# A change to a kernel

A Trainium2 kernel in Tile. Each change is traced through the code before it is run; then its result is given, and at the end why.

## The inputs

From the reference program:

~~~python
D_MODEL = 1024
BATCH = 1
SEQ = 2048
DEPTH = 1
DEC_BATCH = 1
DEC_SEQ = 64
PAST_LEN = 4096
CHUNK = 64
D_MIX = D_MODEL
D_DELTA = D_MIX // 2
D_POOL = D_MIX - D_DELTA
N_DHEADS = 4
HEAD_DIM = D_DELTA // N_DHEADS
D_QKV = 3 * D_DELTA
CONV_W = 4
POOL_WINDOWS = (2, 4, 8, 16)
N_POOL_GROUPS = len(POOL_WINDOWS)
POOL_GROUP = D_POOL // N_POOL_GROUPS
POOL_HIST = max(POOL_WINDOWS) - 1
D_IN = D_QKV + D_DELTA + 2 * N_DHEADS + D_POOL
D_FF = -(-8 * D_MODEL // (3 * 256)) * 256
EPS = 1e-6
kernel_name = "hybrid_gdn_pool_stream_step"
_drawn_inputs = setup_inputs
def setup_inputs(seed: int = 0) -> dict:
    key = jax.random.key(seed)
    ks = jax.random.split(key, 24)
    nrm = lambda k, shape, s: jax.random.normal(k, shape, jnp.float32) * s
    dt = jnp.exp(jax.random.uniform(ks[8], (DEPTH, N_DHEADS), jnp.float32, np.log(1e-3), np.log(0.1)))
    return {
        "x_prompt": nrm(ks[0], (BATCH, SEQ, D_MODEL), 1.0),
        "x_sample": nrm(ks[1], (DEC_BATCH, DEC_SEQ, D_MODEL), 1.0),
        "state_conv": nrm(ks[2], (DEPTH, DEC_BATCH, CONV_W - 1, D_QKV), 1.0),
        "state_delta": nrm(ks[3], (DEPTH, DEC_BATCH, N_DHEADS, HEAD_DIM, HEAD_DIM), 0.3),
        "state_pool": nrm(ks[4], (DEPTH, DEC_BATCH, POOL_HIST, D_POOL), 1.0),
        "norm1_w": 1.0 + nrm(ks[5], (DEPTH, D_MODEL), 0.05),
        "w_in": nrm(ks[6], (DEPTH, D_MODEL, D_IN), D_MODEL ** -0.5),
        "conv_w": nrm(ks[7], (DEPTH, CONV_W, D_QKV), CONV_W ** -0.5),
        "a_log": jnp.log(jax.random.uniform(ks[9], (DEPTH, N_DHEADS), jnp.float32, 1.0, 16.0)),
        "dt_bias": dt + jnp.log(-jnp.expm1(-dt)),
        "onorm_w": 1.0 + nrm(ks[10], (DEPTH, HEAD_DIM), 0.05),
        "pool_w": nrm(ks[11], (DEPTH, N_POOL_GROUPS, POOL_GROUP, POOL_GROUP), POOL_GROUP ** -0.5),
        "pool_scale": 1.0 + nrm(ks[12], (DEPTH, D_POOL), 0.1),
        "w_out": nrm(ks[13], (DEPTH, D_MIX, D_MODEL), D_MIX ** -0.5),
        "norm2_w": 1.0 + nrm(ks[14], (DEPTH, D_MODEL), 0.05),
        "w_gate": nrm(ks[15], (DEPTH, D_MODEL, D_FF), D_MODEL ** -0.5),
        "w_up": nrm(ks[16], (DEPTH, D_MODEL, D_FF), D_MODEL ** -0.5),
        "w_down": nrm(ks[17], (DEPTH, D_FF, D_MODEL), D_FF ** -0.5),
        "normf_w": 1.0 + nrm(ks[18], (D_MODEL,), 0.05),
    }
def setup_inputs(seed=0):
    import zlib
    import numpy as np
    out = dict(_drawn_inputs(seed))
    spreads = {}
    factors = {'onorm_w': 2.68}
    for name, (base, spread) in spreads.items():
        noise = np.random.default_rng([zlib.crc32(name.encode()), seed]).standard_normal(out[name].shape)
        drawn = base * np.exp(spread * noise) if base else spread * noise
        out[name] = __import__('jax').numpy.asarray(drawn.astype(out[name].dtype))
    for name, factor in factors.items():
        out[name] = (out[name] * factor).astype(out[name].dtype)
    return out
~~~

## The kernel

This version passes the check below. Parts that the changes do not touch are left out, as marked.

~~~python
import collections
import heapq
from contextlib import ExitStack
import concourse.bass as bass
import concourse.tile as tile
from concourse import mybir
from concourse._compat import with_exitstack
F16 = mybir.dt.float16
BF16 = mybir.dt.bfloat16
F32 = mybir.dt.float32
F32R = mybir.dt.float32r
AF = mybir.ActivationFunctionType
# ... lines 13 to 15 left out
P = 128
D = 1024
KT = D // P
SEQ = 2048
DEC = 64
NTOK = SEQ + DEC
C = 128
NF = 22
EPS = 1e-6
NH = 4
WIN = (2, 4, 8, 16)
HP = 15
PB = (512, 512, 512, 512)
NB = tuple(n + (DEC if j == 0 else 0) for j, n in enumerate(PB))
T0 = tuple(sum(NB[:j]) for j in range(len(NB)))
NBLK = len(PB)
MB = max(NB)
SO = PB[0] + 3
PSO = PB[0] + HP
# ... lines 35 to 38 left out
PX = PB[0] + 2 * HP + DEC
# ... lines 40 to 47 left out
class Machine:
# ... lines 49 to 51 left out
        self.nc, self.ops, self.seen, self.boost, self.n = nc, [], {}, 0, 0
# ... lines 53 to 56 left out
        self.wire = 0.0
# ... lines 58 to 61 left out
    def span(ap):
        size = mybir.dt.size(ap.dtype)
# ... lines 64 to 66 left out
        if ap.space == DRAM:
            W = t.shape[-1]
# ... lines 69 to 72 left out
        W = pat[0][0]
        row, lo = divmod(off, W)
# ... lines 75 to 81 left out
    def note(self, eng, name, args, kw):
# ... lines 83 to 87 left out
        first = "out" if "out" in kw else 0
# ... lines 89 to 110 left out
    def tile(self, name, tag, bufs, early, behind):
        self.tiles[name] = [tag, False, 0, 0.0, early]
        if behind:
            self.slots.setdefault(tag, [])
            self.later[tag] = bufs
        else:
            self.slots.setdefault(tag, [0.0] * bufs)
        self.queue.setdefault(tag, collections.deque()).append(name)
# ... lines 119 to 139 left out
        ps = any(x.space == PSUM for x in ins + [out])
# ... lines 141 to 248 left out
    def pick(self, ready, t):
        others = sorted(x for x in ready if x[2].kind != "r")
        if others:
            first = others[0]
            held = self.last == "r" and len(others) < len(ready) and t < min(x[2].ready + HOLD[x[0] >= 0] for x in others)
            if held:
                first = min(x for x in ready if x[2].kind == "r")
            ready.remove(first)
            heapq.heapify(ready)
            return first[2]
        return heapq.heappop(ready)[2]
    def run(self, op, t):
        op.start = t
        if op.eng == "tensor":
# ... lines 263 to 265 left out
            elif kind == "r":
                if op.ready <= free:
                    op.start = max(op.ready, free - (0.028 if self.last == "h" else 0.081))
                op.occ, op.lat = op.occ + 0.087, op.lat + 0.087
            elif self.last == "h":
                op.occ, op.lat = op.occ + 0.054, op.lat + 0.054
            else:
                op.occ, op.lat = op.occ + 0.02, op.lat + 0.02
            self.at, self.last = op.start, kind
# ... lines 275 to 281 stand in the diff
                other = "gpsimd" if op.eng == "vector" else "vector"
                more = min(max(self.busy[other] - t, 0.0), op.occ)
                op.occ, op.lat = op.occ + more, op.lat + more
                self.busy[op.eng] = t + op.occ
            self.free[op.eng] = t + op.occ
    def done(self, p, q):
        if p.eng == q.eng and p.eng != "sync":
            return p.start + (0.0 if p.eng == "tensor" else p.lat + self.OWN[p.eng] if id(p) in q.reads else p.occ)
# ... lines 290 to 292 left out
class Engine:
    def __init__(self, machine, eng):
        self.machine, self.eng = machine, eng
    def __getattr__(self, name):
        return lambda *args, **kw: self.machine.note(self.eng, name, args, kw)
class Pool:
    def __init__(self, machine, pool, early=False, behind=False):
        self.machine, self.pool, self.early, self.behind = machine, pool, early, behind
    def tile(self, shape, dtype, tag, name=None, bufs=1):
        t = self.pool.tile(shape, dtype, tag=tag, name=name, bufs=bufs)
        self.machine.tile(t.tensor.name, (id(self.pool), tag), bufs, self.early, self.behind)
        return t
@with_exitstack
def hybrid_kernel(ctx, tc, a, o):
    nc = machine = Machine(tc.nc)
    act = nc.scalar.activation
    tt = nc.vector.tensor_tensor
# ... lines 310 to 315 left out
    def mm(out, lhsT, rhs, start, stop, **kw):
        nc.tensor.matmul(out, lhsT, rhs, start=start, stop=stop, **kw)
        n = 1
        for d in out.shape[1:]:
            n *= d
        cost(n, rhs.dtype)
# ... lines 322 to 325 left out
        def __init__(self, gen, after=0.0, hot=False):
# ... lines 327 to 363 left out
    def pool(name, where=ctx, early=False, behind=False, **kw):
        return Pool(machine, where.enter_context(tc.tile_pool(name=name, bufs=1, **kw)), early, behind)
    cpool, wpool, opool = pool("cpool"), pool("wpool"), pool("opool")
# ... lines 367 to 371 left out
    cp1, gp = pool("cp1", p1, True), pool("gp", p1, True)
    x2d = dpool.tile([KT, P, NTOK], F32, tag="x2d", name="x2d")
    wpd = dpool.tile([KT, P, 512], F32, tag="wpd", name="wpd")
    od = dpool.tile([KT, P, PB[-2]], F32, tag="od", name="od")
    wsd = {"win": dpool.tile([21, 2, P, 1024], F32, tag="wnd", name="wnd"),
           "wout": dpool.tile([KT, 2, P, 1024], F32, tag="wod", name="wod")}
    gsd = {nm: dpool.tile([NF, P, 1024], F32, tag=f"g{nm}", name=f"g{nm}") for nm in KEEP}
    hpd = dpool.tile([NB2, 7, 4, P, N2], F32, tag="hpd", name="hpd")
    def psmm(name):
        if banks:
            banks.append(banks.pop(0))
        tag, n = banks[-1] if banks else ("mm", PSM)
        return psp.tile([P, 512], F32, tag=tag, name=name, bufs=n)
    psg = psmm
    def bank(i, name):
# ... lines 387 to 400 stand in the diff
    nc.vector.memset(onec, 1.0)
    qeps = cpool.tile([P, 1], F32, tag="qeps", name="qeps")
# ... lines 403 to 408 stand in the diff
        win = [("win", m) for m in range(21)]
        at = 5 + 4 * OUT_AFTER
        if j < NBLK - 1:
            plan += win[:at] + ([("wout", m) for m in range(KT)] if j else []) + win[at:]
        else:
            plan += win[:9] + win[17:] + win[9:17]
    plan += [("wout", m, i) for i in range(2) for m in range(KT)]
# ... lines 416 to 428 left out
    for op in order:
        if op[0] == "gu":
            plan.append(("gu", op[2]))
        else:
            plan += [("dn", m, *groups[op[2]]) for m in range(KT)] * len(halves(*op[1:])) if plain(*op[1:]) else [
                ("ds", m, *groups[op[2]]) for m in range(KT // 2)]
# ... lines 435 to 438 left out
    def wtiles(nm, second=False):
# ... lines 440 to 446 left out
    def prep():
        key = plan[state["at"]]
        state["at"] += 1
        if key in stored and key[0] != "gu":
            parts = []
            for i in range(2):
                t = wtiles(f"p{i}")[1]()
                nc.sync.dma_start(out=flat(t), in_=wsd[key[0]][key[1], i])
                parts.append(t)
        elif key[0] in ("win", "wout"):
            parts = []
            for i in range(2):
                raw, t = (f() for f in wtiles(f"p{i}"))
                src = a[key[0]][key[1]][:, 512 * i : 512 * i + 512]
                nc.sync.dma_start(out=raw, in_=wpd[key[1]] if key[0] == "wout" and i else src)
                if key == ("win", 0):
                    r3, h3, l3 = (x.rearrange("p (k c) -> p k c", c=P) for x in (raw, t[:, 0], t[:, 1]))
                    nc.gpsimd.memset(l3[:, :, 64:].bitcast(F32), 0.0)
                    nc.scalar.copy(l3[:, :, :64], r3[:, :, :64])
                    nc.scalar.copy(h3[:, :, :64], r3[:, :, :64])
                    tt(h3[:, :, 64:], r3[:, :, 64:], l3[:, :, :64].bitcast(F32), ALU.subtract)
                else:
                    wsplit(t, raw)
                parts.append(t)
            if len(key) == 2:
                due.append((key, [(wsd[key[0]][key[1], i], t) for i, t in enumerate(parts)]))
        elif key[0] == "dn":
            _, m, f0, G = key
            raw, parts = (f() for f in wtiles("d", m % 2 == 0))
            nc.sync.dma_start(out=raw[:, : G * P], in_=a["wd"][m][:, f0 * P : (f0 + G) * P])
            wsplit(parts, raw, G * P, nc.vector)
        elif key[0] == "ds":
            parts = prep_down(*key[1:])
        else:
            parts = prep_strassen(key)
        ready.append((key, parts))
        while due and due[0][0] != key:
            k, done = due.pop(0)
            for dst, t in done:
                nc.sync.dma_start(out=dst, in_=flat(t))
            stored.add(k)
# ... lines 488 to 503 left out
        for nm, src in (("11", "11"), ("S1", "21"), ("22", "22"), ("12", "12")):
            get(nm, src)
        for nm in ("S3", "S2", "S4"):
# ... lines 507 to 512 left out
        for i, nm in enumerate(FW):
# ... lines 514 to 517 left out
    def prep_down(m, f0, G):
# ... lines 519 to 530 left out
        for i, (nms, raw) in enumerate(((("11", "12"), top), (("S3", "S1"), s31), (("S2", "S4"), s24), (("22",), low[:, right]))):
            part = wtiles(f"d{nms[0]}", i % 2 == 1)[1]()
# ... lines 533 to 541 left out
    def weights(*key):
        weights_ahead()
        k, hl = ready.pop(0)
        assert k == key, (k, key)
        return hl
    def dense(ps, w, acts, lo, n, at=lambda k: (k // 4, k % 4), first=True, last=True):
# ... lines 548 to 555 left out
        ps = psg(nm)[:, :N2]
# ... lines 557 to 562 left out
    def split(dst, sl, src):
        nc.scalar.copy(dst[:, 0, sl], src)
        tt(dst[:, 1, sl], src, dst[:, 0, sl].bitcast(F32), ALU.subtract)
    class Block:
        def __init__(self, j):
# ... lines 568 to 570 left out
            self.kept = j == NBLK - 2
            self.nch = self.PB // C
            self.subs = S0 if self.dec else ((0, self.NB),)
            def segs(sample):
                if not self.dec:
                    return [(0, 0, self.PB, 0)]
                cut = S0[1][0]
                return [(0, 0, cut, 0), (1, 0, self.PB - cut, cut), (1, self.PB - cut, DEC, sample)]
            self.segs, self.psegs = segs(SO), segs(PSO)
            self.YW = SO + DEC if self.dec else self.PB
            self.PW = HP + (PSO + DEC if self.dec else self.PB)
    def stream_x(src, nm, t0, tag="xs"):
# ... lines 583 to 587 left out
    def rstd_pe(tag, r, src, subs, pool, ttag, tbufs):
        for lo, n in subs:
            rs = r[:, lo : lo + n]
            ps = psg(f"rp{tag}{lo}")
            for k in range(KT):
                sq = pool.tile([P, n], F32, tag=ttag, name=f"sq{k}{tag}{lo}", bufs=tbufs)
                act(sq[:, :n], src(k, lo, n), AF.Square)
                mm(ps[:, :n], ones, sq[:, :n], start=k == 0, stop=k == KT - 1)
# ... lines 596 to 601 stand in the diff
            for k in range(KT):
                x = src(k, lo, n)
                if k == 0:
                    act(rs, x, AF.Square)
                else:
                    sq = pool.tile([P, n], F32, tag=ttag, name=f"sq{k}{tag}{lo}", bufs=tbufs)
                    act(sq[:, :n], x, AF.Square)
                    eng.tensor_tensor(out=rs, in0=rs, in1=sq[:, :n], op=ALU.add)
# ... lines 610 to 616 stand in the diff
        nc.scalar.copy(four[:, :, 0, sl], src)
        tt(four[:, :, 1, sl], src, four[:, :, 0, sl].bitcast(F32), ALU.subtract)
    from_x0 = lambda k, lo, n: x0[k // 4][:, k % 4, lo : lo + n]
    def norm_stats(B):
        if B.j == 1:
            B.r = wpool.tile([P, 512], F32, tag="xc", name="rn1", bufs=XBUFS["xc"])
        else:
            B.r = cpool.tile([P, TB2], F32, tag="r", name=f"rn{B.j}")
        if B.j == 0:
            for _ in rstd_pe("n1_0", B.r, from_x0, S0, gp, "ext", 4):
                pass
        else:
            Chain(rstd(f"n1_{B.j}", B.r, stream_x(a["xT"], "xa", B.t0), [(0, B.NB)], gp, "ext", 4, nc.gpsimd))
    def norm_apply(B):
        hh = [bp.tile([P, 4, 2, MB], F32R, tag=f"h{i}", name=f"h{i}_{B.j}") for i in range(2)]
        B.h = [(k, hh[k // 4][:, k % 4]) for k in range(KT)]
        src = stream_x(a["xT"], "xb", B.t0)
        machine.boost = BOOST
        for lo, n in S0 if B.j == 0 else [(0, B.NB)]:
            sl = slice(lo, lo + n)
            for k in range(KT):
                w, h = n1w[:, k : k + 1], B.h[k][1]
                if B.j == 0:
                    t = from_x0(k, lo, n)
                    act(h[:, 0, sl], t, AF.Copy, scale=w)
                    stt(h[:, 1, sl], t, w, h[:, 0, sl].bitcast(F32), ALU.mult, ALU.subtract)
                else:
# ... lines 644 to 653 stand in the diff
            lo = B.subs[p][0] + b
            tt(dst, pp[p][:, b : b + n], B.r[:, lo : lo + n], ALU.mult)
        else:
            nc.scalar.copy(dst, pp[p][:, b : b + n])
    def project(B, *ms):
        ws = [weights("win", m) for m in ms]
        out = [[bank("ok"[i], f"pp{m}_{i}") if m == B.j == 0 else psmm(f"pp{B.j}_{m}_{lo}")
                for i, (lo, n) in enumerate(B.subs)] for m in ms]
        for ks in (range(4), range(4, KT)) if len(ms) > 1 else (range(KT),):
            for m, w, pss in zip(ms, ws, out):
# ... lines 664 to 667 left out
        return out if len(ms) > 1 else out[0]
    def one_k(B, m, w, ps, k, sl):
        t, c = B.h[k][1], slice(k % 4 * P, k % 4 * P + P)
        if m:
            for q, (wi, ai) in enumerate(((0, 0), (0, 1), (1, 0))):
                mm(ps, w[:, wi, c], t[:, ai, sl], start=k == 0 and q == 0, stop=k == KT - 1 and q == 2)
        else:
            cross = (ps, w[:, 1, c], t[:, 1, sl], False, False)
            both = (ps, w[:, 0, c], t[:, 0, sl], k == 0, k == KT - 1)
            for x in (both, cross) if k == 0 else (cross, both):
                mm(*x)
    B = Block(0)
# ... lines 680 to 685 left out
    for nm, w in CONSTS:
# ... lines 687 to 694 left out
    schist = names["sconv"].rearrange("p (m t) -> p m t", t=3)
    sphist = names["spool"].rearrange("p (m t) -> p m t", t=HP)
# ... lines 697 to 708 left out
    negm = cp1.tile([P, P], BF16, tag="negm", name="negm")
    nc.vector.tensor_copy(negm, lm_f[:, 7])
    negm2 = cp1.tile([P, P], BF16, tag="negm2", name="negm2")
    nc.vector.tensor_copy(negm2, lm_f[:, 7])
    nc.vector.memset(negm2[:DEC, DEC:], -1e30)
    id16 = cp1.tile([P, P], F16, tag="id16", name="id16")
    nc.vector.tensor_copy(id16, ident)
    idbf = cp1.tile([P, P], BF16, tag="idbf", name="idbf")
    nc.vector.tensor_copy(idbf, ident)
    chist = cp1.tile([P, 12, 3], F32, tag="chist", name="chist")
    nc.vector.memset(chist, 0.0)
    phist = cp1.tile([P, 4, HP], F32, tag="phist", name="phist")
    nc.vector.memset(phist, 0.0)
    Sp = cp1.tile([P, NH, P], F32, tag="Sp", name="Sp")
    nc.vector.memset(Sp, 0.0)
    def bc(t, nch, n):
        return t.unsqueeze(1).to_broadcast([t.shape[0], nch, n])
    fronts = []
    seqs = []
    class Front:
        def __init__(self, tag, B, h, Yqk, Yvz, c0):
            self.tag, self.B, self.h, self.Yqk, self.Yvz, self.c0 = tag, B, h, Yqk, Yvz, c0
            self.off = c0 * C
# ... lines 732 to 734 left out
        def ps(self, name):
            return bank(self.i % NLEV, name)
        def before(self, n, what):
            return lambda: self.i < n or getattr(fronts[self.i - n], what)
        def chunk(self, i, c):
            Y, r = (self.Yqk, i) if i < 2 else (self.Yvz, 0)
            return Y[:, r, self.off + c * C : self.off + (c + 1) * C]
        def e(self, t):
# ... lines 743 to 768 stand in the diff
            gt = lambda shape, dt, t, bufs, n="": gp.tile(shape, dt, tag=t, name=f"{t.split('_')[0]}{n}_{tag}", bufs=bufs)
            slot = self.i % NLEV
            lev = lambda dt, t, n="", shape=[P, 2, C], bufs=1: gt(shape, dt, f"{t}_{slot}", bufs, n)
            yield self.before(NOUT, "used")
            kn = self.kn = gt([P, 3, 2], F32, "kn", NOUT + 1)
            ktl = self.ktl = gt([P, 2, P], F32, "ktl", NOUT)
# ... lines 775 to 781 left out
            act(kn[:, 2], kn[:, 2], AF.Ln, bias=epsc)
            act(kn[:, 0], kn[:, 2], AF.Exp, scale=0.5)
            act(kn[:, 1], kn[:, 2], AF.Exp, scale=-1.0)
            tt(kn[:, 1], kn[:, 1], self.e(1), ALU.mult)
            ts(kn[:, 2], kn[:, 1], -1.0, None, ALU.mult)
# ... lines 787 to 793 stand in the diff
            n = DEC if self.h is None else C
# ... lines 795 to 806 stand in the diff
            ps = self.ps(f"gr_{tag}")
            for c in range(2):
                ck = slice(self.off + c * C, self.off + (c + 1) * C)
                mm(ps[:, c * 2 * C : (c + 1) * 2 * C], chunk(1, c), self.Yqk[:, :, ck], start=True, stop=True)
            v = ps.rearrange("p (c t n) -> p c t n", t=2, n=C)
            for c in range(2):
                stt(U[:, c], v[:, c, 1, :], kn[:, 1, c : c + 1], U[:, c], ALU.mult, ALU.mult)
            tt(Gam, v[:, :, 0, :], Gam, ALU.mult)
# ... lines 815 to 817 left out
            for l in range(nlev):
                Um = lev(F16, "Um", l, bufs=2)
                nc.gpsimd.tensor_tensor(out=Um, in0=U, in1=bc(lmask[:, l], 2, C), op=ALU.mult)
                new = TV32 if l == nlev - 1 else lev(F16, f"TV{l % 2}", l, [P, 2, 2, C])
                py = self.ps(f"py{l}_{tag}")
                for c in range(2):
                    mm(py[:, c * C : (c + 1) * C], Um[:, c], id16 if l == 0 else TV[:, 0, c], start=True, stop=True)
                if l == 0:
                    idb = bc(id16, 2, C)
                    tt(new[:, 0], idb, two(py), ALU.subtract)
                    nc.gpsimd.tensor_tensor(out=new[:, 1], in0=idb, in1=Um, op=ALU.subtract)
                else:
                    Yt = lev(F16, "Yt", l)
                    nc.scalar.copy(Yt, two(py))
                    yield LAT_A
                    pt = self.ps(f"pt{l}_{tag}")
                    for c in range(2):
                        mm(pt[:, c * C : (c + 1) * C], TV[:, 1, c], Yt[:, c], start=True, stop=True)
                    for c in range(2):
                        mm(pt[:, (c + 2) * C : (c + 3) * C], Yt[:, c], TV[:, 1, c], start=True, stop=True)
                    tt(new, TV, pt.rearrange("p (t c n) -> p t c n", t=2, n=C), ALU.subtract)
# ... lines 839 to 844 left out
            for c in range(2):
                mm(pf[:, c * C : (c + 1) * C], U[:, c], T[:, c], start=True, stop=True)
            tt(F, F, two(pf), ALU.subtract)
            yield LAT_F
            px = self.ps(f"px0_{tag}")
            for c in range(2):
                mm(px[:, c * C : (c + 1) * C], F[:, c], V[:, c], start=True, stop=True)
            tt(T, V, two(px), ALU.add)
            yield LAT_D
            yield self.before(NX, "used")
            X = self.X = gt([P, 2, C], F32, "X", NX)
            px = self.ps(f"px1_{tag}")
            for c in range(2):
                mm(px[:, c * C : (c + 1) * C], F[:, c], T[:, c], start=True, stop=True)
            tt(X, V, two(px), ALU.add)
            self.levels = True
            ptr2 = self.ps(f"ptv_{tag}")
            vtk = self.vtk = gt([P, 2, P], F32, "vtk", NX)
# ... lines 863 to 868 left out
    class Head:
        def __init__(self, tag, B, h, Yqk, Yvz):
            self.tag, self.B, self.h, self.Yqk, self.Yvz = tag, B, h, Yqk, Yvz
            self.prior, self.done = seqs[-1] if seqs else None, False
            seqs.append(self)
            self.f = [Front(f"{tag}{i}", B, h, Yqk, Yvz, 2 * i) for i in range(1 if h is None else 2)]
            for i, f in enumerate(self.f):
                Chain(f.all(), LAT_SILU + 0.5 * i, True)
            Chain(self.all(), LAT_SILU, True)
        def norm(self, W, po, qsq):
            osq = gp.tile([P, 512], F32, tag="osq", name=f"osq_{self.tag}", bufs=2)
            act(osq[:, :W], po[:, :W], AF.Square)
# ... lines 881 to 887 stand in the diff
            nc.gpsimd.tensor_tensor(out=osq[:, :W], in0=osq[:, :W], in1=self.Yvz[:, 1, :W], op=ALU.mult)
            return osq
        def squares(self, W):
            qsq = gp.tile([P, 512], F32, tag="osq", name=f"qsq_{self.tag}", bufs=2)
            act(qsq[:, :W], self.Yqk[:, 0, :W], AF.Square, scale=P * EPS**0.5)
            return qsq
        def all(self):
            yield lambda: (self.prior is None or self.prior.done) and self.f[0].done
            yield from self.sample() if self.h is None else self.prompt()
            self.done = True
        def prompt(self):
# ... lines 899 to 902 left out
            for f in self.f:
                yield lambda: f.done
                for c in range(2):
                    pk = bank("k", f"pk{c}_{f.tag}")
                    mm(pk[:, :P], f.chunk(1, c), S, start=True, stop=True)
                    rhs = gp.tile([P, P], F32, tag="rhs", name=f"rhs{c}_{f.tag}", bufs=2)
                    stt(rhs, pk[:, :P], f.e(0)[:, c : c + 1], f.vtk[:, c, :], ALU.mult, ALU.subtract)
                    yield LAT_D
                    mm(pk[:, P : 2 * P], f.X[:, c], rhs, start=True, stop=True)
                    vn = gp.tile([P, P], F32, tag="vn", name=f"vn{c}_{f.tag}", bufs=2)
                    act(vn, pk[:, P : 2 * P], AF.Copy, scale=f.kn[:, 2, c : c + 1])
                    yield LAT_D
                    osl = slice((f.c0 + c) * C, (f.c0 + c + 1) * C)
                    mm(pk[:, 2 * P : 3 * P], f.ktl[:, c, :], vn, start=True, stop=True)
                    mm(po[:, osl], S, f.Qd[:, c, :], start=True, stop=False)
                    mm(po[:, osl], vn, f.QKG[:, c], start=False, stop=True)
# ... lines 919 to 921 left out
            osq = yield from self.norm(512, po, qsq)
# ... lines 923 to 927 left out
        def sample(self):
# ... lines 929 to 932 left out
            vnm = gp.tile([P, PX], F32, tag="ext", name=f"vnm_{tag}", bufs=4)[:, :512].rearrange(
                "p (c i n) -> p c i n", i=2, n=P)
# ... lines 935 to 958 left out
            osq = yield from self.norm(2 * C, po, qsq)
            split4(self.B.o4, slice(PB[0], MB), osq[:, : 2 * C].rearrange("p (h n) -> p h n", n=DEC))
    def rows(B, pab):
# ... lines 962 to 984 left out
        for lo, n in chunks:
            nc.vector.tensor_tensor_scan(Rt[0:4, lo : lo + n], ones[0:4, :n], Rt[0:4, lo : lo + n], 0.0,
                                         ALU.mult, ALU.add)
        for c, (lo, n) in enumerate(chunks):
# ... lines 989 to 994 left out
        for c, (lo, n) in enumerate(chunks):
            mm(pc[:n, c * 12 : c * 12 + 12], Rt[:, lo : lo + n], sel12, start=True, stop=True)
        act(EC[:, :nch, :], pc[:, : 12 * nch].rearrange("p (c t) -> p c t", t=12), AF.Exp)
        if B.dec:
            ECs = B.ECs = cp1.tile([P, 3, 2], F32, tag="ECs", name="ECs")
            for i in range(2):
                t = slice(i * DEC, (i + 1) * DEC)
                act(ECs[t], pc[t, 12 * nch : 12 * nch + 12].rearrange("p (t c i) -> p t c i", t=3, i=2)[:, :, :, i], AF.Exp)
            YW += DEC
        nc.vector.tensor_copy(Ghl[0:32, :YW], Rt[0:32, :YW])
        tt(Ghl[32:64, :YW], Rt[0:32, :YW], Ghl[0:32, :YW].bitcast(F32), ALU.subtract)
    stash = [wpool.tile([P, 512], F32, tag="xc", name=f"st{i}", bufs=XBUFS["xc"]).rearrange("p (i n) -> p i n", i=2) for i in range(2)]
    def silu(Yt, nm):
        E = gp.tile([P, SO + P], F32, tag="w2", name=f"E{nm}", bufs=2)[:, : Yt.shape[1]]
        act(E, Yt, AF.Exp, scale=-1.0)
        act(E, E, AF.Ln, bias=onec)
        act(E, E, AF.Exp, scale=-1.0)
        tt(Yt, Yt, E, ALU.mult)
    def head_project(B, h, first=None):
        j = B.j
        if len(heads) >= NY:
            drain(lambda: heads[-NY].done)
        Yqk = gp.tile([P, 2, 512], F32, tag="Yqk", name=f"Yqk{j}_{h}", bufs=NY)
        Yvz = gp.tile([P, 2, 512], F32, tag="Yvz", name=f"Yvz{j}_{h}", bufs=NY)
        Yi = [Yqk[:, 0], Yqk[:, 1], Yvz[:, 0], Yvz[:, 1]]
        hs = slice(h * DEC, (h + 1) * DEC)
        Si = [stash[i // 2][:, i % 2, hs] for i in range(4)]
        for i in range(3):
            m = 4 * i + h
            ext = gp.tile([P, PX], F32, tag="ext", name=f"ext{j}_{m}", bufs=4)
            nc.gpsimd.tensor_copy(ext[:, 0:3], chist[:, m, :])
            if B.dec:
                nc.gpsimd.tensor_copy(ext[:, SO : SO + 3], schist[:, m, :])
            pp = first if first and i == 0 else project(B, 1 + 4 * h + i)
            for p, b, n, dst in B.segs:
# ... lines 1030 to 1036 stand in the diff
                    stt(y, ext[:, lo + t : lo + t + n], convw[:, m, t : t + 1], y, ALU.mult, ALU.add)
        pp = project(B, 4 + 4 * h)
        for p, b, n, dst in B.segs:
            evict(B, Yi[3][:, dst : dst + n] if dst < B.PB else Si[3], pp, p, b, n)
        for i, Yt in enumerate(Yi):
            silu(Yt, f"{i}_{j}_{h}")
        out = [Head(f"p{j}_{h}_", B, h, Yqk, Yvz)]
        if B.dec and h == NH - 1:
# ... lines 1045 to 1048 left out
    def pool_group(B, g, pp):
        j, PW, win = B.j, B.PW, WIN[g]
        pe = gp.tile([P, PX], F32, tag="ext", name=f"pe{j}_{g}", bufs=4)
        nc.gpsimd.tensor_copy(pe[:, 0:HP], phist[:, g, :])
        if B.dec:
            nc.gpsimd.tensor_copy(pe[:, PSO : PSO + HP], sphist[:, g, :])
        for p, b, n, dst in B.psegs:
# ... lines 1056 to 1062 stand in the diff
            lo = 2 * step - 1
            nc.gpsimd.tensor_tensor(out=nx[:, lo:PW], in0=cur[:, lo:PW], in1=cur[:, lo - step : PW - step],
                                    op=ALU.add)
            cur, step = nx, 2 * step
        dd = gp.tile([P, PX], F32, tag="pw", name=f"pd{j}_{g}", bufs=2)
        stt(dd[:, HP:PW], cur[:, HP:PW], 1.0 / win, pe[:, HP:PW], ALU.mult, ALU.subtract)
        if j == 0:
            tt(dd[:, HP : HP + 16], cur[:, HP : HP + 16], pcnt[:, g, :], ALU.mult)
            tt(dd[:, HP : HP + 16], dd[:, HP : HP + 16], pe[:, HP : HP + 16], ALU.subtract)
        yield 8.0
        if B.kept:
            nc.sync.dma_start(out=od[4 + g], in_=dd[:, HP:PW])
            return
        yield lambda: B.o is not None
        for s0, sn, dst in [(0, B.PB, 0)] + ([(B.PB, DEC, PSO)] if B.dec else []):
            split(B.o[4 + g], slice(s0, s0 + sn), dd[:, HP + dst : HP + dst + sn])
    def fold_pool():
        for g in range(4):
            ts(poolw[:, g, :], poolw[:, g, :], psc[:, g : g + 1], None, ALU.mult)
            for i in range(2):
# ... lines 1083 to 1088 left out
                mm(ps, poolw[:, g, :], t, start=True, stop=True)
                nc.scalar.copy(t, ps)
                nc.sync.dma_start(out=wpd[sl, :, g * P : (g + 1) * P].rearrange("m p c -> p m c"), in_=t3)
                yield LAT_APPLY
    def new_o(B, pool=None, tag="op", bufs=2):
        four = [(pool or opool).tile([P, 4, 2, MB], F32R, tag=tag or f"h{k}", name=f"op{k}_{B.j}", bufs=bufs) for k in range(2)]
        B.o, B.o4 = [four[k // 4][:, k % 4] for k in range(KT)], four[0]
    def pools(B):
        for gs in ((0,), (1,), (2,), (3,)) if B.dec else ((0,), (1,), (2, 3)):
            pps = project(B, *(17 + g for g in gs))
            for g, pp in zip(gs, pps if len(gs) > 1 else (pps,)):
# ... lines 1100 to 1113 stand in the diff
                    tt(x, ps[:, :n], x, ALU.add)
                    nc.sync.dma_start(out=x2d[m, :, B.t0 + lo : B.t0 + lo + n], in_=x)
    def stats2(b, pool, tag, tbufs):
        r = cpool.tile([P, TB2], F32, tag="r", name=f"r{b}")
        src = stream_x(x2d, f"xd{b}_", TB2 * b)
        yield from rstd(f"n2_{b}", r, src, SUBS2, pool, tag, tbufs, nc.gpsimd)
# ... lines 1120 to 1129 left out
        for k in range(4):
# ... lines 1131 to 1133 left out
            gt(out=t3, in0=b22, in1=b12, op=ALU.subtract)
# ... lines 1135 to 1138 left out
            gt(out=b12, in0=b12, in1=b11, op=ALU.subtract)
# ... lines 1140 to 1143 left out
            gt(out=t2, in0=b22, in1=b12, op=ALU.subtract)
# ... lines 1145 to 1155 left out
    for j in range(NBLK):
        first = None
        if j:
            pab, first = project(B, 0, 1)
        else:
            pab = project(B, 0)
        machine.boost = HOT_ROWS
        rows(B, pab)
        machine.boost = 0
        blocks.append(B)
        nxt = Block(j + 1) if j + 1 < NBLK else None
        B.heads, B.pools = [], []
# ... lines 1168 to 1187 left out
        if nxt is not None:
            pools(B)
            norm_apply(nxt)
        prev, B = B, (nxt if nxt is not None else B)
    hq = {}
    def load_h(b, names):
        for nm in names:
            for k in range(4):
# ... lines 1196 to 1201 left out
                nc.scalar.copy(t[:, 0], raw)
                (nc.gpsimd if b and k in HPOOL else nc.vector).tensor_tensor(
                    out=t[:, 1], in0=raw, in1=t[:, 0].bitcast(F32), op=ALU.subtract)
# ... lines 1205 to 1208 left out
    machine.boost = BOOST
# ... lines 1210 to 1213 left out
    machine.boost = 0
    out_proj(last_prev)
    stats0.wait()
    hA = [bp.tile([P, 6, 2, N2], F32R, tag=f"h{i}", name=f"hA{i}") for i in range(2)]
    for i in range(12):
        hq.setdefault(FH[i // 4], []).append(hA[i // 6][:, i % 6])
    Chain(load_h(0, FH[:3]))
# ... lines 1221 to 1227 stand in the diff
    p1.close()
    f2 = pool("f2", behind=True)
    wq["pool"] = f2
    banks += [("mm", PSM), ("bk", 1), ("mm", PSM), ("bo", 1), ("mm", PSM)] + [(f"b{i}", 1) for i in range(NLEV)]
    for nm in FH[3:]:
# ... lines 1233 to 1236 left out
    def new_y(b):
        ys = [f2.tile([P, 2, N2], F32, tag=f"y{m}", name=f"y{m}_{b}") for m in range(KT)]
# ... lines 1239 to 1241 left out
    def final_norm(b, ys):
        for i in range(2):
            rf = cpool.tile([P, TB2], F32, tag="r", name=f"rf{b}_{i}")
            src = lambda k, *_: ys[k][:, i]
            yield from rstd(f"nf{b}_{i}_", rf, src, [(0, N2)], f2, "t", TB, nc.gpsimd)
            for k in range(KT):
# ... lines 1248 to 1251 left out
        lo = b * TB2 + i * N2
        stt(y, y, nfw[:, k : k + 1], rf[:, :N2], ALU.mult, ALU.mult)
        nc.sync.dma_start(out=o["yT"][k, :, lo : lo + N2], in_=y)
    def last_norm(b, ys, i, done):
        rf = tmp(f"rf{b}_{i}")
        for k in range(KT):
# ... lines 1258 to 1265 left out
        ps = psg(f"rpnf{b}_{i}")[:, :N2]
        mm(ps, ones, rf, start=True, stop=False)
        mm(ps, ones, sq, start=False, stop=True)
        act(rf, ps, AF.Ln, bias=epsc, scale=1.0 / D)
        act(rf, rf, AF.Exp, scale=-0.5)
# ... lines 1271 to 1277 left out
        machine.boost = HURRY
        what(*args)
        machine.boost = 0
    def by_half(n):
        return [(k, wi, 0) for k in range(n) for wi in (0, 1)] + [(k, 0, 1) for k in range(n)]
    def gate_up(b, f):
# ... lines 1284 to 1286 left out
        def add(ps, nw, nh, first=False):
            for n, (i, wi, ai) in enumerate(by_half(4)):
                mm(ps, w[nw][:, wi, i * P : (i + 1) * P], hq[nh][i][:, ai, :], start=first and n == 0, stop=n == 11,
                   skip_group_check=not first)
# ... lines 1291 to 1337 left out
    def factors(b, f, u, v):
# ... lines 1339 to 1341 left out
        def split(nm, x):
            hi, lo = t[nm]
# ... lines 1344 to 1347 left out
        for nm, x in (("11", u[:, 0]), ("21", v[:, 0]), ("22", v[:, 1])):
# ... lines 1349 to 1353 left out
        for nm, x in (("T1", u[:, 1]), ("T2", t2), ("T3", t3), ("T4", t4)):
            split(nm, x)
        return t
    def down_strassen(b, gi, hs, ys):
        f0, G = groups[gi]
        for m in range(KT // 2):
            w = weights("ds", m, f0, G)
            x, y, z = (psmm(f"d{i}{b}_{gi}_{m}")[:, :N2] for i in "xyz")
            for ps, nw, nh, j, i in ((x, "11", "11", 0, 0), (y, "S1", "T1", 1, 1), (z, "12", "21", 0, 0), (x, "S2", "T2", 0, 1),
                                     (y, "S4", "22", 0, 1), (x, "S3", "T3", 1, 1), (x, "22", "T4", 1, 0)):
                first = nw in ("11", "S1", "12")
# ... lines 1365 to 1381 left out
    for op in order:
        b = op[1]
        if op[0] == "gu":
# ... lines 1385 to 1390 left out
            if b in SDOWN:
                gi = max(g for g, (f0, G) in enumerate(groups) if f0 <= f)
                if plain(b, gi):
                    if f == groups[gi][0] or f == groups[gi][0] + 2:
                        two = opool.tile([P, 2, 2, TB2], F32R, tag="op", name=f"h3l{f}", bufs=2)
                    for i in range(2):
                        split(two[:, f % 2], slice(i * N2, (i + 1) * N2), h3[f][:, i])
                    h3[f] = two[:, f % 2]
# ... lines 1399 to 1413 left out
                    Chain(last_norm(b, ys[b], *which, done))
                down(b, op[2], hs, ys[b], which, done)
            if op[2] == len(groups) - 1 and b + 1 < NB2:
                nxt = Chain(between(b))
# ... lines 1418 to 1429 stand in the diff
LAT_F = 1.2
LAT_TV = 2.0
LAT_G = 4.53
LAT_SILU = 7.08
LAT_STAT = 1.63
LAT_APPLY = 1.69
# ... lines 1436 to 1442 stand in the diff
WAIT_STAT = 8.46
CONSTS = (("ident", 128), ("convw", 48), ("onw", 1), ("psc", 4), ("pcnt", 64), ("poolw", 512), ("sgn", 1),
          ("dtb", 1), ("alog", 1), ("sel12", 12), ("sel", 4), ("sconv", 36), ("spool", 60), ("sdelta", 512))
def _layout(inp):
# ... lines 1447 to 1452 left out
    r["xT"] = xa.T.reshape(KT, P, NTOK)
# ... lines 1454 to 1464 left out
    for h in range(NH):
# ... lines 1466 to 1541 left out
~~~

## The check

Each version is built for the chip and then run in the instruction-level simulator with its race detector on. The run must end, and the outputs must be finite and agree with the reference within bounds. A version can fail by a data race, a semaphore race, a deadlock, NaN or inf, wrong values, a read of memory that it has not written, or a refusal by the build. The simulator fills memory that was never written with NaN and refuses most reads of bytes that still belong to an earlier tile. Tile gives a tile its slot at its first write; tiles of one tag take their slots in the order in which the code first writes them, while other ready work may be reordered; a deadlock over slots is found when the kernel is built.

## Change 1, to the kernel above

~~~diff
--- before.py
+++ after.py
@@ -275,7 +275,7 @@
             self.free["tensor"] = op.start + op.occ
         elif op.eng == "sync":
             self.free["sync"] = t + op.occ
-            self.wire = max(self.wire, t + op.occ) + op.size / (400e3 if op.size > 300000 else 320e3)
+            self.wire = max(self.wire, t + op.occ) + op.size / (320e3 if op.size < 300000 else 400e3)
             op.lat = self.wire + 1.35 - t
         else:
             if op.port:
@@ -387,14 +387,15 @@
         return psp.tile([P, 512], F32, tag=f"b{i}", name=name, bufs=1)
     x0 = [opool.tile([P, 4, NB[0]], F32, tag="op", name=f"x0_{i}", bufs=2) for i in range(2)]
     S0 = (0, NB[0] // 2), (NB[0] // 2, NB[0] // 2)
-    for lo, n in S0:
-        for i in range(2):
-            nc.sync.dma_start(out=x0[i][:, :, lo : lo + n],
-                              in_=a["xT"][4 * i : 4 * i + 4, :, lo : lo + n].rearrange("k p t -> p k t"))
     CW = a["consts"].shape[1]
     consts = cp1.tile([P, CW], F32, tag="consts", name="consts")
     ones = cpool.tile([P, P], F32, tag="ones", name="ones")
     nc.vector.memset(ones, 1.0)
+    idle = psmm("idle")
+    for i in range(WARM):
+        mm(idle[:, :P], ones, ones, start=True, stop=True)
+    onesr = cpool.tile([P, P], F32R, tag="onesr", name="onesr")
+    nc.vector.tensor_copy(onesr, ones)
     epsc = cpool.tile([P, 1], F32, tag="epsc", name="epsc")
     nc.vector.memset(epsc, EPS)
     onec = cpool.tile([P, 1], F32, tag="onec", name="onec")
@@ -403,6 +404,10 @@
     nc.vector.memset(qeps, P * EPS * EPS)
     nw = cpool.tile([P, 3 * KT], F32, tag="nw", name="nw")
     nc.sync.dma_start(out=nw, in_=a["nw"])
+    for lo, n in S0:
+        for i in range(0, KT, 2):
+            nc.sync.dma_start(out=x0[i // 4][:, i % 4 : i % 4 + 2, lo : lo + n],
+                              in_=a["xT"][i : i + 2, :, lo : lo + n].rearrange("k p t -> p k t"))
     n1w, n2w, nfw = (nw[:, i * KT : (i + 1) * KT] for i in range(3))
     plan = []
     for j in range(NBLK):
@@ -596,6 +601,11 @@
             act(rs, ps[:, :n], AF.Ln, bias=epsc, scale=1.0 / D)
             act(rs, rs, AF.Exp, scale=-0.5)
             yield (lo, n)
+    def colsum(ps, x, hi, lo):
+        nc.scalar.copy(hi, x)
+        tt(lo, x, hi.bitcast(F32), ALU.subtract)
+        mm(ps, onesr, hi, start=True, stop=False)
+        mm(ps, onesr, lo, start=False, stop=True)
     def rstd(tag, r, src, subs, pool, ttag, tbufs, eng):
         for lo, n in subs:
             rs = r[:, lo : lo + n]
@@ -610,7 +620,7 @@
                 yield LAT_STAT
             yield WAIT_STAT
             ps = psg(f"rp{tag}{lo}")
-            mm(ps[:, :n], ones, rs, start=True, stop=True)
+            colsum(ps[:, :n], rs, *(pool.tile([P, n], F32R, tag=ttag, name=f"{i}{tag}{lo}", bufs=tbufs) for i in ("hi", "lo")))
             act(rs, ps[:, :n], AF.Ln, bias=epsc, scale=1.0 / D)
             act(rs, rs, AF.Exp, scale=-0.5)
     def split4(four, sl, src):
@@ -644,10 +654,10 @@
                     t = src(k, lo, n)
                     stt(t, t, w, B.r[:, sl], ALU.mult, ALU.mult)
                     split(h, sl, t)
-            if B.j == lo == 0:
-                machine.boost = 2 * BOOST
-                prep()
-                machine.boost = BOOST
+                if B.j == lo == 0 and k == 1:
+                    machine.boost = 2 * BOOST
+                    prep()
+                    machine.boost = BOOST
         machine.boost = 0
     def evict(B, dst, pp, p, b, n):
         if B.j == 0:
@@ -743,26 +753,26 @@
             if self.h is None:
                 return self.B.ECs[:, t]
             return self.B.EC[:, self.c0 : self.c0 + 2, 4 * t + self.h]
-        def rowmm(self, ps, start):
+        def rowmm(self, ps):
             G = self.B.Ghl
             if self.h is None:
                 for h in range(NH):
                     mm(ps[:, h * DEC : (h + 1) * DEC], selp[:, h, :].to_broadcast([P, P]), G[:, SO : SO + DEC],
-                       start=start, stop=start or h == NH - 1)
+                       start=True, stop=True)
             else:
                 mm(ps[:, : 2 * C], selp[:, self.h, :].to_broadcast([P, P]), G[:, self.off : self.off + 2 * C],
-                   start=start, stop=True)
+                   start=True, stop=True)
         def negmm(self, ps):
             G = self.B.Ghl
             if self.h is None:
                 for h in range(NH):
                     mm(ps[:, h * DEC : (h + 1) * DEC], G[:, SO : SO + P], seln[:, h, :].to_broadcast([P, DEC]),
-                       start=False, stop=False)
+                       start=False, stop=h == NH - 1, skip_group_check=True)
             else:
                 for c in range(2):
                     at = self.off + c * C
                     mm(ps[:, c * C : (c + 1) * C], G[:, at : at + C], seln[:, self.h, :].to_broadcast([P, C]),
-                       start=False, stop=False)
+                       start=False, stop=c == 1, skip_group_check=True)
         def all(self):
             tag, chunk = self.tag, self.chunk
             two = lambda ps: ps[:, : 2 * C].rearrange("p (c n) -> p c n", n=C)
@@ -787,7 +797,7 @@
             yield self.before(NLEV, "levels")
             TV32 = lev(F32, "TV32", "", [P, 2, 2, C])
             gb = self.ps(f"gb_{tag}")
-            self.rowmm(gb, True)
+            self.rowmm(gb)
             EG = TV32[:, 0]
             act(EG, two(gb), AF.Exp)
             EL = self.EL = gt([P, NH if self.h is None else 2, 1], F32, "EL", NOUT)
@@ -795,12 +805,11 @@
             nc.gpsimd.tensor_copy(EL, EG.rearrange("p c n -> p (c n)").rearrange("p (e n) -> p e n", n=n)[:, :, n - 1 : n])
             Qd = self.Qd = gt([P, 2, C], F32, "Qd", NOUT)
             tt(Qd, self.Yqk[:, 0, self.off : self.off + 2 * C].rearrange("p (c n) -> p c n", n=C), EG, ALU.mult)
-            dd = self.ps(f"dd_{tag}")
-            mm(dd[:, : 2 * C], idbf, bc(negm2 if self.h is None else negm, 2, C), start=True, stop=False)
-            self.negmm(dd)
-            self.rowmm(dd, False)
+            mm(gb[:, : 2 * C], idbf, bc(negm2 if self.h is None else negm, 2, C), start=False, stop=False,
+               skip_group_check=True)
+            self.negmm(gb)
             Gam = self.QKG = gt([P, 2, C], F32, "Gam", NOUT)
-            act(Gam, two(dd), AF.Exp)
+            act(Gam, two(gb), AF.Exp)
             U = lev(F32, "Gst")
             nc.gpsimd.tensor_tensor(out=U, in0=Gam, in1=bc(ident, 2, C), op=ALU.subtract)
             yield LAT_G
@@ -881,7 +890,10 @@
             tt(osq[:, :W], osq[:, :W], qsq[:, :W], ALU.add)
             yield LAT_A
             ps = bank("k", f"os_{self.tag}")
-            mm(ps[:, :W], ones, osq[:, :W], start=True, stop=True)
+            if seqs[-1] is self and self.B.j == NBLK - 1:
+                mm(ps[:, :W], ones, osq[:, :W], start=True, stop=True)
+            else:
+                colsum(ps[:, :W], osq[:, :W], *(gp.tile([P, 512], F32R, tag="osh", name=f"os{i}_{self.tag}", bufs=2)[:, :W] for i in "hl"))
             act(osq[:, :W], ps[:, :W], AF.Ln, bias=qeps, scale=1.0 / P)
             act(osq[:, :W], osq[:, :W], AF.Exp, scale=-0.5)
             stt(osq[:, :W], po[:, :W], onw, osq[:, :W], ALU.mult, ALU.mult)
@@ -1030,7 +1042,7 @@
                 evict(B, ext[:, 3 + dst : 3 + dst + n], pp, p, b, n)
             nc.gpsimd.tensor_copy(chist[:, m, :], ext[:, B.PB : B.PB + 3])
             if B.dec:
-                nc.sync.dma_start(out=o["csamp"][m], in_=ext[:, SO + DEC : SO + DEC + 3])
+                nc.gpsimd.tensor_copy(schist[:, m, :], ext[:, SO + DEC : SO + DEC + 3])
             for y, lo, n in [(Yi[i], 0, B.PB)] + ([(Si[i], SO, DEC)] if B.dec else []):
                 act(y, ext[:, lo : lo + n], AF.Copy, scale=convw[:, m, 0:1])
                 for t in range(1, 4):
@@ -1056,7 +1068,7 @@
             evict(B, pe[:, HP + dst : HP + dst + n], pp, p, b, n)
         nc.gpsimd.tensor_copy(phist[:, g, :], pe[:, B.PB : B.PB + HP])
         if B.dec:
-            nc.sync.dma_start(out=o["psamp"][g], in_=pe[:, PSO + DEC : PSO + DEC + HP])
+            nc.gpsimd.tensor_copy(sphist[:, g, :], pe[:, PSO + DEC : PSO + DEC + HP])
         cur, step = pe, 1
         while step < win:
             nx = gp.tile([P, PX], F32, tag="pw", name=f"pw{j}_{g}_{step}", bufs=2)
@@ -1100,14 +1112,15 @@
                 B.pools.append(Chain(pool_group(B, g, pp)))
     def out_proj(B):
         acts = [(k, B.o[k]) for k in (4, 5, 6, 7, 0, 1, 2, 3)]
+        first = 4 if B.kept else KT - 1
         late = [B.j - NBLK + 2] if B.j >= NBLK - 2 else []
         src = stream_x(a["xT"], "xc", B.t0, "xc")
-        for ms in ((0, 1), *((m,) for m in range(2, KT))) if B.kept else ((m,) for m in range(KT)):
+        for ms in ((0, 1), *((m,) for m in range(2, KT))) if B.kept or B.j == NBLK - 1 else ((m,) for m in range(KT)):
             ws = [weights("wout", m, *late) for m in ms]
             for lo, n in B.subs:
                 xs = [src(m, lo, n) for m in ms]
                 pss = [psmm(f"pz{B.j}_{m}_{lo}") for m in ms]
-                for part in (acts[:4], acts[4:]) if len(ms) > 1 else (acts,):
+                for part in (acts[:first], acts[first:]) if len(ms) > 1 else (acts,):
                     for w, ps in zip(ws, pss):
                         dense(ps, w, part, lo, n, first=part[0] is acts[0], last=part[-1] is acts[-1])
                 for m, x, ps in zip(ms, xs, pss):
@@ -1221,7 +1234,7 @@
     drain(lambda: all(g.done for g in B.heads) and all(c.done for c in B.pools))
     out_proj(B)
     drain()
-    for nm, t in (("cprompt", chist), ("pprompt", phist)):
+    for nm, t in (("cprompt", chist), ("pprompt", phist), ("csamp", schist), ("psamp", sphist)):
         nc.sync.dma_start(out=o[nm].rearrange("m p t -> p m t"), in_=t)
     for nm, t in (("dprompt", Sp), ("dsamp", Ss)):
         nc.sync.dma_start(out=o[nm].rearrange("h k v -> k h v"), in_=t)
@@ -1418,12 +1431,13 @@
     drain()
     machine.issue()
 AHEAD = 3
+WARM = 12
 PSM = 3
 BOOST = 100000
 HOLD = 0.4, 3.0
 BACKLOG, IDLE, AHEAD_OPS = 4.0, 0.0, 400
 MARGIN = {"tensor": 0.25, "vector": 0.1, "scalar": 0.1, "gpsimd": 0.1, "sync": 2.0}
-NY, NLEV, NOUT, NX = 3, 3, 5, 3
+NY, NLEV, NOUT, NX = 3, 3, 3, 2
 XBUFS = {"xs": 4, "xc": 3}
 LAT_A = 1.5
 LAT_D = 1.5
@@ -1436,7 +1450,7 @@
 TB = 7
 LATER = 1
 HURRY = 400
-KEEP = ("S1", "S2", "S3", "S4")
+KEEP = ("11", "S1", "S2", "12", "S3", "S4", "22")
 HOT_ROWS = BOOST
 HPOOL = (0, 1, 2, 3)
 LAT_LOAD = 0.6
~~~

### Trace

**1. The hunks in order.**
- a. `wire`: cost-model constant only.
- b. `x0` loads removed here; `idle = psmm("idle")` takes `WARM` matmuls; new F32R tile `onesr`.
- c. `x0` loads reissued after `nw`, two k-tiles per DMA.
- d. New `colsum`.
- e. `rstd` calls it, with `hi` and `lo` of tag `ttag`.
- f. `prep()` moves into the k loop.
- g. `rowmm` always has `start=True, stop=True`; `negmm` gains `stop` and `skip_group_check`.
- h. `dd` removed; the mask matmul and `negmm` accumulate into `gb` (tag `b{slot}`).
- i. `Head.norm` uses `colsum` with new tag `osh`, bufs 2.
- j. The `csamp` and `psamp` DMAs become GpSimd copies into `schist` and `sphist`.
- k. `out_proj`: `first`, and the pair (0, 1) for the last block.
- l. Final stores of `schist` and `sphist`.
- m. `WARM` 12, `NOUT` 3, `NX` 2, `KEEP` seven names.

**2. Hunks a, b, c.** The cost differs only at size exactly 300000. `idle[:, :P]` is written 12 times from `ones`, which the memset wrote, and is never read. `onesr` is written by a VectorE copy before any `colsum`. NB[0] = 576, so S0 = (0, 288), (288, 288). Trips i = 0, 2, 4, 6 write `x0[0][:, 0:2]`, `x0[0][:, 2:4]`, `x0[1][:, 0:2]`, `x0[1][:, 2:4]` from `xT[i:i+2]`. All eight k-tiles are covered in both halves.

**3. Hunks d, e.** `hi` is written by ScalarE and `lo = x - hi` by VectorE, both in SBUF. The two matmuls form one group with `start` on the first, and both operands are F32R. Two slots of `ttag` are live together; the printed calls give bufs 4 (`ext`) and TB = 7 (`t`), while the caller of `stats2` is left out. The `sq` tiles are finished before `WAIT_STAT`, so two slots can come free.

**4. Hunk f.** The condition holds once, at j = 0, lo = 0, k = 1. The number and order of `prep()` calls are the same as before.

**5. Hunks g, h, prompt fronts (`self.h` set).** `rowmm` issues one matmul, `mm(ps[:, : 2 * C], ..., start=True)`. It clears the bank's bits and sets those of columns 0:256. `act(EG, two(gb), AF.Exp)` then reads the bank, after `stop=True` has ended the group; on hardware, the Trainium skill, "PSUM — Partial Sum Buffer", allows a synchronised read even of a partial sum. The mask matmul with `start=False` over 0:256 adds, and `negmm` adds over 0:128 and 128:256. The total is row + mask + neg, the same three terms that `dd` held.

**6. Hunks g, h, the sample front (`self.h is None`).** `rowmm` issues four matmuls into the same bank, all with 128 output partitions and `start=True`. The same skill page states that a first-flagged matmul clears the written-bits of the whole 2 KiB bank on the quadrants it writes, and leaves the data. The Trainium skill, "TensorE: Matmul & The Clock Gate", states that matmuls start and end in queue order.
- h = 0 writes 0:64; bits set on 0:64.
- h = 1 clears the bank and writes 64:128; bits set only on 64:128.
- h = 2 leaves bits only on 128:192.
- h = 3 leaves bits only on 192:256.

Whatever order the four are issued in, only the last one's 64 columns keep their bits. `EG` reads data, not bits, so it is still right.

**7. Does the mask matmul add to the row term?** `mm(gb[:, : 2 * C], idbf, bc(negm2 ...), start=False)` adds where bits are set and overwrites where they are clear. Columns 0:192 are overwritten with the mask alone, and 192:256 hold row + mask. `negmm` then adds everywhere, since the mask matmul set all 256 columns. For three heads `Gam = exp(mask + neg)`, without the row term. In the old code `dd` began with one `start=True` matmul over 0:256 and `rowmm(dd, False)` added the row term to all four heads. No new line restores it, and the simulator follows these bits.

**8. What does the lost term produce, finite values or inf?** `Ghl` comes from the add-scan of `Rt` and `EG = exp(row)` scales `Qd`, so row is the cumulative log-decay G_j, at most 0. The intended unmasked entry is exp(G_j − G_i), at most 1 and equal to 1 on the diagonal; this is why `U = Gam - ident` has a zero diagonal. The new entry is exp(−G_i), at least 1. The lines that form the per-token decay (962 to 984) are left out. From the inputs, A lies in 1 to 16 and dt in 0.001 to 0.1, and the projection term of unit spread raises the mean softplus by roughly 1.6. A typical A·dt of 0.08 gives −G near 8 at token 64; a head with dt near 0.05 gives 40 or more. float32 `Exp` overflows only past 88, so `Gam` itself is probably finite.

**9. Following it into the F16 levels.** `U` is scaled by k·k and `kn[:, 1]` = β/|k|², a factor below 1, typically about 0.05 to 0.3. `Um = lev(F16, ...)` holds `U * lmask`, and float16 ends at 65504, about e^11.1. One affected head with −G above about 13 to 14 turns `Um` into inf, which needs a mean decay of only about 0.2 per token. Each head reaches that with a chance near 40 percent. Below that, `TV` and `Yt` are F16 as well and multiply the entries level by level (`pt = TV·Yt`), so entries of size 10 to 1000 compound past 65504 within a few levels. An inf in a matmul operand meets the zeros of the other operand and gives NaN. It passes through `X` into the sample output and `dsamp`. With three heads affected, overflow is more likely than finite error.

**10. Hunk i.** `osh` adds 2 × 2 KiB per partition, and `onesr` 512 bytes. `NOUT` 5→3 frees 2 KiB each of `ktl`, `Qd` and `Gam`; `NX` 3→2 frees 1 KiB each of `X` and `vtk`. The net SBUF use falls. The `used` waits take the same constants as the `bufs`, so the slot counts and the waits shrink together; the line that sets `used` is left out.

**11. Hunks j, l.** For each m, `ext[:, SO : SO + 3]` reads `schist[:, m, :]` before the new copy overwrites it, once, in block 0. `sphist` follows the same pattern for each g. Both are views of `consts` in `cp1`, and the stores come before `p1.close()`. Shapes [P, 12, 3] and [P, 4, 15] match `chist` and `phist`.

**12. Hunks k, m.** For the last block, `first` = 7 gives parts of 7 and 1 operands. `start` falls on the first part and `stop` on the last, and two `psmm` tiles fit PSM = 3. The `weights` order m = 0..7 matches the plan. `KEEP` raises the number of DRAM tiles in `gsd` from four to seven; the lines that use them are left out.

**13. Weighing.** The overwrite in step 7 occurs on every schedule and is the only fault the printed lines show. `skip_group_check=True` is set on the matmuls that reopen the group, so a group-check error is not indicated. The lost term makes `Gam` grow exponentially and feeds F16 tiles, so the forecast is inf or NaN in the sample front. Finite wrong values are the second possibility, if the drawn decay rates are small.

Verdict before the run: it produces NaN or inf (chance of passing: 4 in 100).

### Result

The version produced NaN or inf.

~~~text
NonfiniteError: Um0_s0_817 has 5 nonfinite elements, 0.0152587890625%
~~~

## Trying a fix

Steps 6, 7 and 9 found this: the sample front's `rowmm` restarts the bank per head, so the mask overwrites three row terms. `Um0_s0_817` is that front's level-0 F16 `Um`; its 5 nonfinite elements are 0.0152587890625% of 128 × 256.

~~~diff
--- before.py
+++ after.py
@@ -759,5 +759,5 @@
                 for h in range(NH):
                     mm(ps[:, h * DEC : (h + 1) * DEC], selp[:, h, :].to_broadcast([P, P]), G[:, SO : SO + DEC],
-                       start=True, stop=True)
+                       start=h == 0, stop=True, skip_group_check=h > 0)
             else:
                 mm(ps[:, : 2 * C], selp[:, self.h, :].to_broadcast([P, P]), G[:, self.off : self.off + 2 * C],
~~~

Only head 0 clears the bank. Heads 1 to 3 find clear bits on their own columns, overwrite them and set the bits, so all 256 columns keep their bits and the mask adds. The patch needs head 0 to issue first: all four share inputs and go to one bank, so code order is likely. `skip_group_check` matches `negmm`, while every start flag stays effective. A fault after this front could still be hidden. Chance of passing: 83 in 100.

The patched version passed the check.

The pass confirms that the sample front's repeated `start=True` was the fault. The patch cures it in the sample front; the prompt fronts issue one `rowmm` matmul each and never had the fault. It keeps the single bank `gb`, and no part of the change is given up. It was not run on a chip. That head 0 issues first rests on code order. No other printed place shows the slip.

## Why change 1 failed

The Trainium skill, "PSUM — Partial Sum Buffer", gives the deciding rule: a first-flagged matmul clears the written-bits of the whole bank on its quadrants, and a matmul without the flag adds where a bit is set and overwrites where it is clear. The repeated `start=True` stood in the original `rowmm` too, but there `gb` was only read; the sum was built in `dd`, opened by one matmul over 0:256. By that page a chip would overwrite likewise, with no error (not run).

The trace in hindsight. Steps 6 and 7 decided the case and hold, and step 9 named `Um` as the tile that overflows. Steps 8 and 9 rested on left-out decay lines and on guessed rates; the message settles nonfinite against finite error, at level 0, so the compounding through `TV` and `Yt` was not needed. Steps 3, 10 and 12 rested partly on left-out lines: the caller of `stats2`, the setter of `used`, the uses of `gsd`. The patched version leaves those hunks as they are and passes, which settles them for the simulator. It also keeps the reuse of `gb` for prompt fronts, as step 5 expected, and for the sample front. The trace named no second fault, and none appeared.

To carry over. When a change accumulates with `start=False` onto a PSUM bank that earlier matmuls filled, list for each branch which columns still hold written-bits: after several `start=True` matmuls into one bank on the same quadrants only the last one's columns do. Then follow the lost term through any `Exp` into the narrowest dtype downstream.
